# A change to a kernel

A Trainium2 kernel in raw Bass. Each change is traced through the code before it is run; then its result is given, and at the end why.

## The inputs

From the reference program:

~~~python
D_MODEL = 2048
BATCH = 1
SEQ = 256
DEPTH = 1
PLE_DIM = 256
D_MIX = D_MODEL
MLSTM_HEADS = 4
MLSTM_HEAD_DIM = (D_MIX // 2) // MLSTM_HEADS
MLSTM_WIDTH = MLSTM_HEADS * MLSTM_HEAD_DIM
MLSTM_CHUNK = 64
FOX_HEADS = 8
FOX_HEAD_DIM = (D_MIX - MLSTM_WIDTH) // FOX_HEADS
FOX_WIDTH = FOX_HEADS * FOX_HEAD_DIM
FOX_BLOCK = 128
D_FF = ((8 * D_MODEL // 3 + 255) // 256) * 256
CONV_WIDTH = 3
EPS = 1e-6
IN_SIZES = (MLSTM_WIDTH, MLSTM_WIDTH, MLSTM_WIDTH, MLSTM_WIDTH, MLSTM_HEADS, MLSTM_HEADS,
            FOX_WIDTH, FOX_WIDTH, FOX_WIDTH, FOX_HEADS)
IN_TOTAL = sum(IN_SIZES)
D_MIX_2 = D_MODEL
CONV_W = D_MIX_2 // 2
CONV_GROUPS = 16
GLA_HEADS = 4
GLA_DV = D_MIX_2 - CONV_W
HEAD_V = GLA_DV // GLA_HEADS
GLA_DK = GLA_DV // 2
HEAD_K = GLA_DK // GLA_HEADS
GATE_RANK = 16
GATE_TAU = 16
CHUNK = 64
CONV_K = 3
D_FF_2 = 5632
D_IN = 3 * CONV_W + 2 * GLA_DK + 2 * GLA_DV + GATE_RANK
_drawn_inputs = setup_inputs
def setup_inputs(seed=0):
    out = dict(first_inputs(seed))
    for name, value in second_inputs(seed + 1).items():
        if name != "x":
            out[name + "_2"] = value
    return out
def setup_inputs(seed=0):
    import zlib
    import numpy as np
    out = dict(_drawn_inputs(seed))
    spreads = {}
    factors = {'mlstm_out_g': 7.127,
     'fox_q_g': 8.0,
     'fox_k_g': 8.0,
     'ffn_norm_g': 3.949,
     'conv_b': 5.588,
     'ple_norm_g': 200.0,
     'b_mod_2': 4.752,
     'mix_pre_w_2': 12.787,
     'mix_post_w_2': 42.672,
     'gate_w2_2': 3.214,
     'gate_b_2': 200.0,
     'gla_norm_w_2': 200.0,
     'ffn_pre_w_2': 19.517,
     'ffn_post_w_2': 43.632}
    for name, (base, spread) in spreads.items():
        noise = np.random.default_rng([zlib.crc32(name.encode()), seed]).standard_normal(out[name].shape)
        drawn = base * np.exp(spread * noise) if base else spread * noise
        out[name] = __import__('jax').numpy.asarray(drawn.astype(out[name].dtype))
    for name, factor in factors.items():
        out[name] = (out[name] * factor).astype(out[name].dtype)
    return out
~~~

## The kernel

This version passes the check below. Parts that the changes do not touch are left out, as marked.

~~~python
from concourse import bass, mybir
F32 = mybir.dt.float32
F32R = mybir.dt.float32r
I32 = mybir.dt.int32
ALU = mybir.AluOpType
ACT = mybir.ActivationFunctionType
AX_X = mybir.AxisListType.X
P = 128
T = 256
D = 2048
KC = D // P
EPS = 1e-6
STRIP = 512
NB = STRIP // P
GK = 2
RING = 4
MH, MD = 4, 256
FH, FD = 8, 128
GH, GDK, GDV = 4, 128, 256
GATE_TAU = 16.0
D_FF = 5632
FB = D_FF // P
FOX_OUT = MH * MD // P
# ... lines 24 to 28 left out
NORM_CHUNKS = (2, 2, 4, 4, 4)
NORM_WHOLE = 2
# ... lines 31 to 38 left out
PCOL = {}
N_PAR = 0
for _name, _rows in PARAM_ROWS:
    PCOL[_name] = N_PAR
# ... lines 43 to 47 left out
    def __init__(self, pairs, groups, unrolled=False, mod=None, mods=(), mod_first=(), rows=(), late=False, lead=0):
        self.pairs, self.G, self.unrolled, self.late, self.lead = pairs, groups, unrolled, late, lead
        self.rows = range(2 * pairs) if rows == "all" else rows
        self.mod, self.mods, self.mod_first = mod, mods, mod_first
        self.g0, self.n0, self.h0 = Layer.count_g, Layer.count_n, Layer.count_h
# ... lines 53 to 55 left out
    def group(self, i, s, j):
        return i * (2 * self.G) + (self.g0 + s * self.G + j)
# ... lines 58 to 82 left out
        first = self.mod_first[n] if self.mod_first else 0
        at, groups = j - first, self.G - first
# ... lines 85 to 97 left out
def plan_layers():
    Layer.count_g = Layer.count_n = Layer.count_h = 0
    g16, g44 = KC // GK, FB // GK
# ... lines 101 to 107 stand in the diff
        "proj1a": Layer(1, 1, unrolled=True, rows="all"),
        "gate1b": Layer(1, g16, unrolled=True, rows="all"),
# ... lines 110 to 121 left out
    def wait(self):
        self.eng.wait_ge(self.sem, self.n if self.i is None else self.i * self.per + (self.n - self.first * self.per))
    def do(self, ins):
        self.mark(ins)
        self.wait()
    def enter(self, i, per, first=0):
        self.i, self.per, self.first, self.start = i, per, first, self.n
# ... lines 129 to 135 left out
def for_pairs(eng, layer, body, steps=None, per=0, peel=False):
    if layer.unrolled:
        for i in range(layer.pairs):
            body(i)
        return
    if peel:
        body(0, True)
    with eng.Fori(int(peel), layer.pairs) as i:
        if steps:
            steps.enter(i, per, int(peel))
        body(i)
        if steps:
            steps.leave(layer.pairs - int(peel))
def two_block_kernel(nc, a, out):
    layers = plan_layers()
    g16 = KC // GK
# ... lines 152 to 154 left out
    w_in1, w_out1, w_up1, w_down1 = (blocks(a[k][0]) for k in ("w_in", "w_out", "w_up", "w_down"))
# ... lines 156 to 162 left out
    def plain(w, first=0):
# ... lines 164 to 166 left out
    in1_strips = [(FOX0 + e * 1024 + f * STRIP, 32 + e * 8 + f * NB) for f in range(2) for e in range(3)] \
        + [(e * 1024 + f * STRIP, e * 8 + f * NB) for f in range(2) for e in range(3)] \
        + [(3 * 1024 + f * STRIP, 24 + f * NB) for f in range(2)]
    in2_strips = [(3072, 24), (3584, 28), (4096, 32), (4608, 36), (1024, 8), (2048, 16), (1536, 12), (2560, 20),
# ... lines 171 to 181 stand in the diff
        "out2": plain(w_out2), "up2": up(w_up2), "down2": plain(w_down2),
    }
    at = [-(-nc.sbuf_base // 32) * 32]
    place = {}
    def sb(name, shape, dt=F32, over=None, skip=0):
        size = 4
        for n in shape[1:]:
            size *= n
        if over is None:
            offset = at[0]
            at[0] += -(-size // 32) * 32
        else:
            offset = place[over] + skip
        place[name] = offset
        return nc.alloc_sbuf_tensor_at(name, shape, dt, offset=offset)
# ... lines 197 to 199 left out
    xs = sb("xs", [P, KC, 2 * T], F32R)
    z2 = sb("z2", [P, 2, D], over="xs")
    xr = sb("xr", [P, 2, D])
# ... lines 203 to 207 left out
    xf = sb("xf", [P, FH, 2 * T], F32R, over="hs", skip=40 * T * 4)
    cf = [sb(f"cf{k}", [P, NB, 2 * T], F32R, over="hs", skip=blk * T * 4) for k, blk in enumerate((8, 60))]
    par = sb("par", [P, N_PAR + 1])
# ... lines 211 to 214 left out
    conv_tmp = sb("conv_tmp", [P, NB, T], over="mod_w")
    ident = sb("ident", [P, P])
# ... lines 217 to 222 stand in the diff
    table_of = sb("table_of", [P, 1])
    fox_qk_g = sb("fox_qk_g", [P, 1])
    stat = sb("stat", [P, 7, 16])
    gain_turned = sb("gain_turned", [KC, P])
    PS = nc.alloc_psum_tensor("PS", [P, 8, STRIP], F32)
# ... lines 228 to 230 left out
    shifted = mix[:, 0:16, :]
# ... lines 232 to 234 left out
    in1_diag = mixcols(56, T).rearrange("p (t n) -> p t n", t=2)
    square_out = act_out[:, :, :].rearrange("p (t b) n -> p t (b n)", t=2)
    gain_row = half[:, 2:4, :].rearrange("p a n -> p (a n)")
    IN1, FFN1, PLE, MIX2, POST2, FFN2, POSTF = range(7)
# ... lines 239 to 246 left out
    def rstd_of(m, t=None):
        return stat[:, m, 12:14] if t is None else stat[:, m, 12 + t:13 + t]
    def strip_cols(k):
        return slice(k * STRIP, (k + 1) * STRIP)
# ... lines 251 to 262 left out
    w_full = [sem(f"w_full{i}") for i in range(RING)]
    hi_made = sem("hi_made")
    lo_made = sem("lo_made")
    w_used = sem("w_used")
    half_made = sem("half_made")
    evac_done = sem("evac_done")
    mod_full = [sem(f"mod_full{i}") for i in range(MOD_RING)]
# ... lines 270 to 276 stand in the diff
        gain_turned gain_copied gate_rows_stored neg_F_loaded neg_M_loaded neg_FM_loaded
        f_logits f_max f_exp f_probs f_turned f_copied f_out f_ready
# ... lines 279 to 281 left out
    S = {n: sem(n) for n in names}
# ... lines 283 to 290 left out
    CONV_HALF = {7: 0, 9: 1}
    def spare(name, n):
        return 4 * ((layers[name].n0 + n + 1) % 2)
# ... lines 294 to 322 left out
        return ((0, 0), (0, P), (1, 0), (1, T), (2, 0), (2, T), (3, 0), (3, T), (0, 0))[l]
    def x_turned(k):
# ... lines 325 to 330 stand in the diff
    shift_m, scale_m, gate_m, shift_f, scale_f, gate_f = (modT[:, k * KC:(k + 1) * KC] for k in range(6))
    def mod_sums(c0, c1):
        return modT[:, c0:c1], mod_part[:, 0, c0:c1], mod_part[:, 1, c0:c1]
    block = nc.Block()
    with block as block:
        @block.sync
        def _(sp):
# ... lines 338 to 341 left out
            def stream(name):
                layer = layers[name]
                def pair(i):
                    for s in range(2):
                        for j in range(layer.G):
                            slot = layer.slot_int(i, s, j) if layer.unrolled else layer.slot(s, j)
                            if name == "in1a" and s == 0 and j in (0, 2, RING):
                                for k in {0: (0,), 2: (1,), RING: (2, 3)}[j]:
                                    load_x(k)
                            sp.wait_ge(lo_made, layer.group(i, s, j) + 1)
                            sp.dma_start(w_raw[:, slot, :, :], source[name](i, s, j)).then_inc(w_full[slot], 16)
                for_pairs(sp, layer, pair)
# ... lines 354 to 413 left out
        def _(act):
            steps = Steps(act, S["act_step"])
            tally = Tally()
            def wait(name, by=1):
                act.wait_ge(S[name], tally.next(name, by))
# ... lines 419 to 435 left out
            def stream(name, piece=None, side=None, evac=None, opening=None):
                layer = layers[name]
                def pair(i, first=False):
                    for s in range(2):
                        for j in range(layer.G):
                            if layer.lead > 1 and layer.last_strip(i, s):
                                if j == layer.G - layer.lead:
                                    evac(layer, i, s, 0)
                                if j == layer.G - 1:
                                    evac(layer, i, s, 1)
                            elif j == layer.G - 1:
                                if not layer.in_rows(i, s):
                                    copy_half(layer, i, s)
                                elif evac:
# ... lines 450 to 456 stand in the diff
                            if side:
                                side(2 * i + s, j)
                for_pairs(act, layer, pair, peel=piece is not None)
            def all_out(name):
                act.wait_ge(evac_done, 2 + layers[name].end)
            def row_squares(m, k, out=square_out):
                for t in range(2):
                    ins = nc.scalar.activation(out[:, t, :], xr[:, t, strip_cols(k)], ACT.Square, accum_out=part(m, t, k))
                ins.then_inc(S["row_sq"], 1)
            def half_squares(m, t, k, src, made, out=square_out):
                nc.scalar.activation(out[:, t, :], src, ACT.Square, accum_out=part(m, t, k)).then_inc(S[made], 1)
            def post_squares(m, half):
                def evac(layer, i, s, half_strip):
                    k = 2 * i + s
                    bank = 4 * ((layer.n0 + s) % 2)
                    for t in range(2) if half_strip is None else (half_strip,):
                        if half_strip == 0:
                            act.wait_ge(S["row_half"], half)
                        else:
                            act.wait_ge(w_used, layer.group(i, s, layer.G - 1) + 1 + RING)
                        half_squares(m, t, k, PS[:, bank + t, :], "y_sq")
                        if half_strip is not None:
                            std(m, t)
                return evac
# ... lines 481 to 487 left out
            def preload(func):
                steps.wait()
                steps.mark(nc.scalar.activation(table_of[:, :], ones[:, 0:1], func))
            def squares_beside(name, m):
                def side(n, j):
                    if n and j == 2:
                        act.wait_ge(evac_done, layers[name].n0 + n + 2)
                        row_squares(m, n - 1)
                return side
            def std(m, t=None):
                wait("var_made")
                nc.scalar.activation(deviation(m, t), deviation(m, t), ACT.Sqrt).then_inc(S["std_made"], 1)
            def norm_hi(name, gain, shift, q):
                c0, n = sum(NORM_CHUNKS[:q]), NORM_CHUNKS[q]
                wait("xn_turned")
# ... lines 503 to 514 stand in the diff
            def norm_start(name, gain, shift, after):
                norm_hi(name, gain, shift, 0)
# ... lines 517 to 527 stand in the diff
                    nc.scalar.activation(g_hi[:, 4 * k:4 * k + 4, 0:n], raw[:, 4 * k:4 * k + 4, :], ACT.Copy)\
                        .then_inc(S["gate_hi"], 1)
            def gate_half(ps, n):
                wait("gate_ps")
                nc.scalar.activation(act_out[0:n, 0, :], PS[0:n, ps + 3, T:2 * T], ACT.Copy).then_inc(S["gate_half"], 1)
            def log_sigmoid_parts(src, dst, made):
                steps.do(nc.scalar.activation(dst, src, ACT.Abs))
                steps.do(nc.scalar.activation(dst, dst, ACT.Exp, scale=-1.0))
                nc.scalar.activation(dst, dst, ACT.Ln, bias=1.0).then_inc(S[made], 1)
            act.dma_start(par[:, 0:KC], a["params"][:, 0:KC]).then_inc(S["gain_loaded"], 16)
# ... lines 538 to 591 left out
            def mixers1(n, j):
# ... lines 593 to 657 left out
                if n == 9 and j in (4, 6):
                    split_upper(2 * (j - 4), 32 + 2 * (j - 4), xf)
# ... lines 660 to 691 stand in the diff
                        act.wait_ge(evac_done, layer.strip(i, 0) + 3)
                        nc.scalar.activation(act_out[:, :, :], act_out[:, :, :], func).then_inc(S["gelu_made"], 1)
                    if s == 1 and j == at:
                        act.wait_ge(S["h2_made"], i + (base + 1))
                        nc.scalar.activation(hs[:, bass.ds(i * NB, NB), 0:T], half[:, :, :], ACT.Copy).then_inc(S["h2_hi"], 1)
                return piece
            def down_side(up, piece):
                def side(n, j):
# ... lines 700 to 702 left out
            up1_piece = hidden(ACT.Gelu, 1, 0)
# ... lines 704 to 807 left out
            def out2_side(n, j):
                if j == 2:
                    load_gain("out2", n, 0)
                if (n, j) == (2, 1):
# ... lines 812 to 818 stand in the diff
            up2_opening = norm_start("up2", scale_f, shift_f, "out2")
            up2_piece = hidden(ACT.Silu, 4, layers["up1"].pairs)
            stream("up2", piece=up2_piece, opening=up2_opening)
            down2_side = down_side("up2", up2_piece)
            def down2_beside(n, j):
# ... lines 824 to 826 left out
                if j == layers["down2"].G - 8:
# ... lines 828 to 834 stand in the diff
            tally = Tally()
            V = nc.vector
            def wait(name, by=1):
                dve.wait_ge(S[name], tally.next(name, by))
# ... lines 839 to 858 left out
            def stream(name, evac, per=0, piece=None, side=None, opening=None):
                layer = layers[name]
                def pair(i, first=False):
                    for s in range(2):
                        for j in range(layer.G):
                            ps = PS[:, 4 * ((layer.n0 + s) % 2):4 * ((layer.n0 + s) % 2) + NB, :]
                            if layer.lead > 1 and layer.last_strip(i, s):
                                if j == layer.G - layer.lead:
                                    evac(layer, i, s, ps, 0)
                                if j == layer.G - 1:
                                    evac(layer, i, s, ps, 1)
                            elif j == layer.G - 1 and evac:
                                if not layer.in_rows(i, s):
                                    dve.wait_ge(half_made, layer.halved(i, s))
# ... lines 873 to 879 stand in the diff
                            if piece and (s or not first):
                                piece(layer, i if s else i - 1, 1 - s, j)
                            if side:
                                side(2 * i + s, j)
                for_pairs(dve, layer, pair, steps, per, peel=piece is not None)
# ... lines 885 to 890 left out
            def every_block(row):
                return row.rearrange("p (b t) -> p b t", b=1).broadcast_to([P, NB, T])
            def to_listed(strips, rstd=None):
                def evac(layer, i, s, ps, _):
# ... lines 895 to 904 left out
                    elif rstd is None:
                        V.tensor_tensor(mix[:, blk:blk + NB, :], ps[:, :, 0:T], half[:, :, :], ALU.add).then_inc(evac_done, 1)
                    else:
                        steps.do(V.tensor_tensor(half[:, :, :], ps[:, :, 0:T], half[:, :, :], ALU.add))
# ... lines 909 to 925 stand in the diff
            def last_mean(m, t=None):
                if t is None:
                    last, mean = parts(m, 3, 4)[:, :, 0], mean_part(m)
                else:
                    last, mean = part(m, t, 3), stat[:, m, 8 + t:9 + t]
                V.scalar_tensor_tensor(deviation(m, t), last, 1.0 / D, mean, ALU.mult, ALU.add).then_inc(S["var_made"], 1)
            def whole_mean(m, n):
                steps.do(V.tensor_reduce(mean_part(m), parts(m, 0, n), AX_X, ALU.add))
                V.tensor_scalar(deviation(m), mean_part(m), 1.0 / D, EPS, ALU.mult, ALU.add).then_inc(S["var_made"], 1)
            def rstd(m, t=None):
                wait("std_made")
                steps.do(V.reciprocal(rstd_of(m, t), deviation(m, t)))
            def norm_start(name, gain, shift, after):
                def scale(q):
# ... lines 940 to 942 left out
                    ins.then_inc(S["xn_made"], 1)
                def lo(q):
# ... lines 945 to 965 stand in the diff
                scale(3)
                lo(1)
                late_lo(after, 2)
# ... lines 969 to 981 stand in the diff
            def gate_lo(raw, n):
                for k in range(4):
                    wait("gate_hi")
                    V.tensor_tensor(g_lo[:, 4 * k:4 * k + 4, 0:n], raw[:, 4 * k:4 * k + 4, :],
                                    g_hi[:, 4 * k:4 * k + 4, 0:n].bitcast(F32), ALU.subtract).then_inc(S["gate_lo"], 1)
# ... lines 987 to 992 stand in the diff
                for slot in (2 * k, 2 * k + 1):
# ... lines 994 to 996 left out
            def in1_norm(n, j):
                if (n, j) in ((0, 0), (0, 2)):
                    scaled_lo(x_turned(2 + j // 2), "mix_norm_g", 2 + j // 2)
                if (n, j) == (0, 3):
# ... lines 1001 to 1010 stand in the diff
                if (n, j) == (0, 6):
                    wait("rstd_spread")
                    V.tensor_copy(in1_rstd, PS[:, spare("in1a", 0) + 2, 0:T]).then_inc(S["rstd_copied"], 1)
                    wait("rstd_copied")
# ... lines 1015 to 1132 left out
            def mixers1_end(n, j):
                if (n, j) == (0, 1):
                    mlstm_var(spare("out1", 0))
                if (n, j) == (0, 2):
                    mlstm_norm(MH - 1)
# ... lines 1138 to 1154 stand in the diff
                    if lag:
                        ins = V.scalar_tensor_tensor(dst[:, b, lag:T], src[:, b, 0:T - lag], w, dst[:, b, lag:T],
# ... lines 1157 to 1162 left out
            def conv_params(name, first, n_rows, stride):
                src = par[:, PCOL[name]:PCOL[name] + n_rows * stride].rearrange("p (w f) -> p w f", f=stride)
                steps.do(V.tensor_copy(conv_p[:, 0:n_rows, :], src[:, :, bass.ds(first, NB)]))
            def hidden_product(i, base, gate):
                dve.wait_ge(S["gelu_made"], i + (base + 1))
                V.tensor_tensor(half[:, :, :], act_out[:, :, :], gate, ALU.mult).then_inc(S["h2_made"], 1)
            def hidden_lo(i, base):
                dve.wait_ge(S["h2_hi"], i + (base + 1))
                h = hs[:, bass.ds(i * NB, NB), :]
# ... lines 1172 to 1177 stand in the diff
                if s == 0 and j < 2:
                    steps.do(conv(half, act_out, j, bias=True))
                if s == 0 and j == 2:
                    conv(half, act_out, j).then_inc(evac_done, 1)
                if s == 1 and j == 0:
# ... lines 1183 to 1189 stand in the diff
                        piece(layers[up], layers[up].pairs - 1, 1, j)
                return side
# ... lines 1192 to 1212 left out
                    V.tensor_tensor(ps_in[:, :, T:2 * T], turned_in(4 * (layers["gate1a"].n0 % 2) + 2, 1),
                                    ps_in[:, :, 0:T].bitcast(F32), ALU.subtract).then_inc(S["p_ready"], 1)
# ... lines 1215 to 1242 left out
                    V.sem_inc(S["gate_vec_made"], 1)
# ... lines 1244 to 1412 left out
        def _(pe):
            tally = Tally()
            M = nc.tensor.matmul
            def wait(name, by=1):
# ... lines 1417 to 1431 stand in the diff
                            turning = norm and (turn or layer.unrolled and i == 0) and s == 0
# ... lines 1433 to 1436 left out
                            if not apart:
                                pe.wait_ge(lo_made, layer.group(i, s, j) + (1 + RING))
                            if ready is not None and s == 0 and not apart:
                                for n_chunk in range(len(chunks)):
                                    if sum(chunks[:n_chunk]) == GK * j:
                                        pe.wait_ge(S["x_ready"], ready + n_chunk + 1)
# ... lines 1443 to 1449 stand in the diff
                                    M(o, x_hi, w_hi[:, slot, k, :], start=begin, stop=False)
# ... lines 1451 to 1453 left out
                            if layer.in_rows(i, s):
# ... lines 1455 to 1457 left out
                                elif j == layer.G - layer.lead:
                                    for late_j in range(j, layer.G):
                                        pe.wait_ge(lo_made, layer.group(i, s, late_j) + (1 + RING))
                                        ins = rows_half(0, late_j)
# ... lines 1462 to 1468 stand in the diff
                                        for k in range(GK):
# ... lines 1470 to 1484 left out
                                if apart:
# ... lines 1486 to 1494 left out
                                    else:
                                        pe.wait_ge(lo_made, layer.group(i, s, j) + (1 + RING))
                                        all_lo()
                                        pe.wait_ge(S["x_ready"], ready + n_chunk + 1)
# ... lines 1499 to 1504 left out
                                    ins = all_lo()
# ... lines 1506 to 1514 stand in the diff
                wait("xn_made")
                c0, turned = sum(NORM_CHUNKS[:q]), norm_turned(name, q)
# ... lines 1517 to 1519 left out
                ins.then_inc(S["xn_turned"], 1)
            def keep_running(name, n):
                pe.wait_ge(evac_done, layers[name].n0 + 1)
                for _ in range(n):
                    M(PS[:, 4 * (layers[name].n0 % 2) + 1, 0:P], ones[:, :], ident[:, :], start=True, stop=True)
            def turn_strip(name, n, k):
                turned = turned_in(spare(name, n) + 2, 2)
                for b in range(NB):
                    for t in range(2):
                        ins = nc.tensor.transpose(turned[:, b, t * P:(t + 1) * P], xr[:, t, (NB * k + b) * P:(NB * k + b + 1) * P],
                                                  ident[:, :])
                ins.then_inc(S["xn_turned"], 1)
# ... lines 1532 to 1559 left out
            turn_x(0)
# ... lines 1561 to 1566 stand in the diff
                    turn_x(2 + j // 2)
                if (n, j) == (0, 1):
# ... lines 1569 to 1577 stand in the diff
                    pe.wait_ge(evac_done, layers["in1a"].n0 + 3)
# ... lines 1579 to 1676 left out
            def mixers1_end(n, j):
                if (n, j) == (0, 1):
                    pe.wait_ge(evac_done, layers["out1"].n0 + 2)
# ... lines 1680 to 1689 stand in the diff
            def down1_side(n, j):
                after_up("up1", n, j)
# ... lines 1692 to 1704 stand in the diff
                    turned = turned_in(4 * (layers["gate1a"].n0 % 2) + 2, 1)
                    for c in range(2):
                        for t in range(2):
                            ins = nc.tensor.transpose(turned[:, c, t * P:(t + 1) * P], p_rows[:, t, c * P:(c + 1) * P], ident[:, :])
# ... lines 1709 to 1715 stand in the diff
            def mixers2(n, j):
                ps = spare("in2", n)
                if j == 1:
                    pe.wait_ge(evac_done, layers["in2"].n0 + n + 2)
# ... lines 1720 to 1759 left out
                if j == layers["in2"].G - 1:
# ... lines 1761 to 1765 left out
                        wait("g_o")
# ... lines 1767 to 1776 stand in the diff
                    pe.wait_ge(evac_done, 2 + layers["up2"].end)
# ... lines 1778 to 1795 left out
    for at, col, n in ((0, m_gates, MH), (32, m_gates + MH, MH), (64, f_gates, FH)):
# ... lines 1797 to 1815 left out
~~~

## The check

Each version is built for the chip and then run in the instruction-level simulator with its race detector on. The run must end, and the outputs must be finite and agree with the reference within bounds. A version can fail by a data race, a semaphore race, a deadlock, NaN or inf, wrong values, a read of memory that it has not written, or a refusal by the build. The simulator fills memory that was never written with NaN and refuses most reads of bytes that still belong to an earlier tile.

## Change 1, to the kernel above

~~~diff
--- before.py
+++ after.py
@@ -101,7 +101,7 @@
     return {
         "in1a": Layer(1, g16, unrolled=True),
         "in1b": Layer(6, g16, unrolled=True, mod=0, mods=(4, 4, 4, 4, 4, 4, 3, 4, 3, 1, 4, 1), rows=(0, 3, 6, 9)),
-        "out1": Layer(2, g16, unrolled=True, rows="all", late=True, lead=4),
+        "out1": Layer(2, g16, unrolled=True, rows="all"),
         "up1": Layer(11, g16, mod=40),
         "down1": Layer(2, g44, unrolled=True, mod=128, mods=(6, 14, 14, 14), mod_first=(g16, 0, 0, 0), rows="all"),
         "gate1a": Layer(1, g16, unrolled=True, rows="all"),
@@ -171,11 +171,16 @@
                   (0, 0), (512, 4), (5120, 40), (5632, 44)]
     def listed(w, strips):
         return lambda i, s, j: w[:, GK * j:GK * j + GK, strips[2 * i + s][0]:strips[2 * i + s][0] + STRIP]
-    def rotated(w, first):
-        return lambda i, s, j: w[:, (GK * j + first) % KC:(GK * j + first) % KC + GK,
-                                 (2 * i + s) * STRIP:(2 * i + s + 1) * STRIP]
+    def out1_first(n):
+        return FOX_OUT if n < 3 else 0
+    def out1_rows(w):
+        def rows(i, s, j):
+            n = 2 * i + s
+            c = (GK * j + out1_first(n)) % KC
+            return w[:, c:c + GK, n * STRIP:(n + 1) * STRIP]
+        return rows
     source = {
-        "in1a": listed(w_in1, in1_strips), "in1b": listed(w_in1, in1_strips[2:]), "out1": rotated(w_out1, FOX_OUT),
+        "in1a": listed(w_in1, in1_strips), "in1b": listed(w_in1, in1_strips[2:]), "out1": out1_rows(w_out1),
         "up1": up(w_up1),
         "down1": plain(w_down1), "gate1a": plain(w_gate1), "proj1a": plain(w_proj1), "gate1b": plain(w_gate1, 2),
         "proj1b": plain(w_proj1, 2), "in2": listed(w_in2, in2_strips),
@@ -217,6 +222,7 @@
     ones = sb("ones", [P, P])
     causal = sb("causal", [P, P])
     causalT = sb("causalT", [P, P])
+    up1_rstd = sb("up1_rstd", [P, T], over="causal")
     half = sb("half", [P, NB, T])
     act_out = sb("act_out", [P, NB, T])
     conv_p = sb("conv_p", [P, 4, NB])
@@ -270,7 +276,7 @@
     mod_used = sem("mod_used")
     names = """gain_loaded par_loaded c_loaded gate_loaded gate2_loaded p_loaded gw2_loaded consts cleared pad2_zeroed masks_made
         x_turned cact_made row_sq y_sq var_made std_made hn_hi x_ready
-        diag_made rstd_spread rstd_copied xn_made xn_turned row_half row_added gate_rstd gate_vec_made gate_vec_stored gain_row_loaded
+        diag_made rstd_spread rstd_copied xn_made xn_turned row_half gate_rstd gate_vec_made gate_vec_stored gain_row_loaded
         gate_hi gate_lo gate_ps gate_half gate_sum gate_ln gates_ready y_hi
         m_scores m_arg m_masked m_exp m_weighed m_num m_floor m_h m_sq m_ss m_var m_std m_og m_y
         f_sq f_ss f_var f_std f_rstd f_rows f_rows_copied f_rows_stored f_rows_loaded f_normed cols_turned cols_made
@@ -325,6 +331,8 @@
         return turned_in(4 + 2 * (k % 2), 2)
     def turned_in(bank, n):
         return PS[:, bank:bank + n, :].rearrange("p b (e t) -> p (b e) t", t=T)
+    def raw_at(c):
+        return (c + KC // 2) % KC
     def norm_turned(name, q):
         first, n = ((0, 1), (1, 1), (2, 2), (0, 2), (2, 2))[q]
         return turned_in(spare(name, 0) + first, n)
@@ -450,7 +458,7 @@
                                     evac(layer, i, s, None)
                             if not (layer.late and layer.from_end(i, s, j) == 1):
                                 split_hi(layer, i, s, j)
-                            if opening and s == 0 and j < 2 and (first or layer.unrolled and i == 0):
+                            if opening and s == 0 and (first or layer.unrolled and i == 0):
                                 opening(j)
                             if piece and (s or not first):
                                 piece(layer, i if s else i - 1, 1 - s, j)
@@ -503,12 +511,9 @@
                 turned = norm_turned(name, q)
                 for b in range(n):
                     c = c0 + b
-                    if shift is None:
-                        ins = nc.scalar.activation(xs[:, c, 0:T], turned[:, b, :], ACT.Copy, scale=gain[:, c:c + 1])
-                    else:
-                        to = xs[:, c, 0:T] if q < NORM_WHOLE else shifted[:, c, :]
-                        ins = nc.scalar.activation(to, turned[:, b, :], ACT.Identity, scale=gain[:, c:c + 1], bias=shift[:, c:c + 1])
-                if shift is not None and q >= NORM_WHOLE:
+                    to = xs[:, c, 0:T] if q < NORM_WHOLE else shifted[:, c, :]
+                    ins = nc.scalar.activation(to, turned[:, b, :], ACT.Identity, scale=gain[:, c:c + 1], bias=shift[:, c:c + 1])
+                if q >= NORM_WHOLE:
                     steps.do(ins)
                     ins = nc.scalar.activation(xs[:, c0:c0 + n, 0:T], shifted[:, c0:c0 + n, :], ACT.Copy)
                 ins.then_inc(S["hn_hi"], 1)
@@ -517,11 +522,14 @@
                 norm_hi(name, gain, shift, 1)
                 late_hi(after)
                 norm_hi(name, gain, shift, 2)
-                return lambda j: norm_hi(name, gain, shift, 3 + j)
-            def scaled_hi(src, gain, k):
+                def opening(j):
+                    if j < 2:
+                        norm_hi(name, gain, shift, 3 + j)
+                return opening
+            def scaled_hi(src, gain, k, at=int):
                 for b in range(NB):
                     c = NB * k + b
-                    ins = nc.scalar.activation(xs[:, c, 0:T], src[:, b, :], ACT.Copy, scale=par[:, PCOL[gain] + c:PCOL[gain] + c + 1])
+                    ins = nc.scalar.activation(xs[:, at(c), 0:T], src[:, b, :], ACT.Copy, scale=par[:, PCOL[gain] + c:PCOL[gain] + c + 1])
                 ins.then_inc(S["hn_hi"], 1)
             def gate_hi(raw, n):
                 for k in range(4):
@@ -660,32 +668,33 @@
                 if n == 11 and j == 5:
                     act.wait_ge(evac_done, layers["in1b"].n0 + n + 2)
                     nc.scalar.activation(mix[:, 24:28, :], mix[:, 24:28, :], ACT.Sigmoid).then_inc(S["m_og"], 1)
+            def raw_operand_hi(name, n, k):
+                wait("xn_turned")
+                scaled_hi(turned_in(spare(name, n) + 2, 2), "ffn_norm_g", k, raw_at)
             def mixers1_end(n, j):
                 if (n, j) == (0, 2):
                     mlstm_std()
                 if (n, j) == (0, 4):
                     wait("m_y")
                     split_upper(4, 4)
-                if (n, j) == (2, 1):
-                    preload(ACT.Sqrt)
                 squares_beside("out1", FFN1)(n, j)
+                if n and j == 4:
+                    if n == 3:
+                        act.wait_ge(w_used, layers["out1"].group(1, 1, KC // 2 // GK - 1) + 1 + RING)
+                    raw_operand_hi("out1", n, n - 1)
             stream("in1b", side=mixers1)
             act.wait_ge(w_used, RING + layers["in1b"].end_g)
             wait("m_y")
             split_upper(0, 0)
             all_out("in1b")
             nc.scalar.activation(mix[:, 28:32, :], mix[:, 28:32, :], ACT.Sigmoid).then_inc(S["m_og"], 1)
-            def add_squares(layer, i, s, t):
-                if t is None:
-                    return
-                if t:
-                    all_out("out1")
-                else:
-                    wait("row_added")
-                half_squares(FFN1, t, 3, xr[:, t, strip_cols(3)], "row_sq")
-            stream("out1", side=mixers1_end, evac=add_squares)
-            std(FFN1)
-            up1_opening = norm_start("up1", par[:, PCOL["ffn_norm_g"]:PCOL["ffn_norm_g"] + KC], None, "out1")
+            stream("out1", side=mixers1_end)
+            def up1_opening(j):
+                if j == 1:
+                    raw_operand_hi("up1", 0, 3)
+                    row_squares(FFN1, 3)
+                if j == 2:
+                    std(FFN1)
             def hidden(func, at, base):
                 def piece(layer, i, s, j):
                     if s == 0 and j == 4:
@@ -812,7 +821,7 @@
                     preload(ACT.Sqrt)
                 if (n, j) == (3, 5):
                     outer_squares(FFN2, 0)
-            stream("out2", side=out2_side, evac=post_squares(POST2, 3))
+            stream("out2", side=out2_side, evac=post_squares(POST2, 2))
             for k in range(1, 4):
                 outer_squares(FFN2, k)
             std(FFN2)
@@ -828,7 +837,7 @@
                     load_gain("down2", n, 1)
                 if (n, j) == (1, 1):
                     preload(ACT.Sqrt)
-            stream("down2", side=down2_beside, evac=post_squares(POSTF, 4))
+            stream("down2", side=down2_beside, evac=post_squares(POSTF, 3))
         @block.vector
         def _(dve):
             steps = Steps(dve, S["dve_step"])
@@ -873,7 +882,7 @@
                                 evac(layer, i, s, ps, None)
                             if not (layer.late and layer.from_end(i, s, j) <= 2):
                                 split_lo(layer, i, s, j)
-                            if opening and s == 0 and j < 2 and (first or layer.unrolled and i == 0):
+                            if opening and s == 0 and (first or layer.unrolled and i == 0):
                                 opening(j)
                             for m in layer.mod_tiles(i, s, j):
                                 mod_tile(layer, i, m)
@@ -909,17 +918,10 @@
                         V.tensor_tensor(mix[:, blk:blk + NB, :], half[:, :, :], every_block(rstd), ALU.mult)\
                             .then_inc(evac_done, 1)
                 return evac
-            def to_rows(layer, i, s, ps, t):
+            def to_rows(layer, i, s, ps, _):
                 x = xr[:, :, strip_cols(2 * i + s)]
-                if t == 0:
-                    wait("row_half")
-                    V.tensor_tensor(x[:, 0, :], x[:, 0, :], ps[:, 0, :], ALU.add).then_inc(S["row_added"], 1)
-                    return
                 strip_used(layer, i, s)
-                if t is None:
-                    V.tensor_tensor(x, x, ps[:, 0:2, :], ALU.add).then_inc(evac_done, 1)
-                else:
-                    V.tensor_tensor(x[:, 1, :], x[:, 1, :], ps[:, 1, :], ALU.add).then_inc(evac_done, 1)
+                V.tensor_tensor(x, x, ps[:, 0:2, :], ALU.add).then_inc(evac_done, 1)
             def early_mean(m):
                 steps.do(V.tensor_reduce(mean_part(m), parts(m, 0, 3), AX_X, ALU.add))
                 steps.do(V.tensor_scalar(mean_part(m), mean_part(m), 1.0 / D, EPS, ALU.mult, ALU.add))
@@ -945,21 +947,20 @@
                     c0, n = sum(NORM_CHUNKS[:q]), NORM_CHUNKS[q]
                     turned = norm_turned(name, q)
                     wait("hn_hi")
-                    if shift is not None and q >= NORM_WHOLE:
+                    if q >= NORM_WHOLE:
                         V.tensor_tensor(xs[:, c0:c0 + n, T:2 * T], shifted[:, c0:c0 + n, :], xs[:, c0:c0 + n, 0:T].bitcast(F32),
                                         ALU.subtract).then_inc(S["x_ready"], 1)
                         return
-                    if shift is not None:
-                        for b in range(n):
-                            ins = V.tensor_scalar(shifted[:, c0 + b, :], xs[:, c0 + b, 0:T].bitcast(F32), shift[:, c0 + b:c0 + b + 1], None,
-                                                  ALU.subtract)
-                        steps.do(ins)
+                    for b in range(n):
+                        ins = V.tensor_scalar(shifted[:, c0 + b, :], xs[:, c0 + b, 0:T].bitcast(F32), shift[:, c0 + b:c0 + b + 1], None,
+                                              ALU.subtract)
+                    steps.do(ins)
                     for b in range(n):
                         c = c0 + b
-                        less = shifted[:, c, :] if shift is not None else xs[:, c, 0:T].bitcast(F32)
-                        ins = V.scalar_tensor_tensor(xs[:, c, T:2 * T], turned[:, b, :], gain[:, c:c + 1], less, ALU.mult, ALU.subtract)
+                        ins = V.scalar_tensor_tensor(xs[:, c, T:2 * T], turned[:, b, :], gain[:, c:c + 1], shifted[:, c, :],
+                                                     ALU.mult, ALU.subtract)
                     ins.then_inc(S["x_ready"], 1)
-                m = {"up1": FFN1, "in2": MIX2, "up2": FFN2}[name]
+                m = {"in2": MIX2, "up2": FFN2}[name]
                 for q in range(3):
                     scale(q)
                 lo(0)
@@ -969,13 +970,16 @@
                 scale(4)
                 lo(2)
                 late_lo(after, 1)
-                return lambda j: lo(3 + j)
-            def scaled_lo(src, gain, k):
+                def opening(j):
+                    if j < 2:
+                        lo(3 + j)
+                return opening
+            def scaled_lo(src, gain, k, at=int):
                 wait("hn_hi")
                 for b in range(NB):
                     c = NB * k + b
-                    ins = V.scalar_tensor_tensor(xs[:, c, T:2 * T], src[:, b, :], par[:, PCOL[gain] + c:PCOL[gain] + c + 1],
-                                                 xs[:, c, 0:T].bitcast(F32), ALU.mult, ALU.subtract)
+                    ins = V.scalar_tensor_tensor(xs[:, at(c), T:2 * T], src[:, b, :], par[:, PCOL[gain] + c:PCOL[gain] + c + 1],
+                                                 xs[:, at(c), 0:T].bitcast(F32), ALU.mult, ALU.subtract)
                 ins.then_inc(S["x_ready"], 1)
             def pcols(name, n=KC):
                 return par[:, PCOL[name]:PCOL[name] + n]
@@ -987,6 +991,11 @@
             def gate_add(ps, n):
                 wait("gate_half")
                 steps.do(V.tensor_tensor(mix[0:n, 72, :], PS[0:n, ps + 3, 0:T], act_out[0:n, 0, :], ALU.add))
+            def rstd_diag(m):
+                rstd(m)
+                for t in range(2):
+                    ins = V.tensor_scalar(in1_diag[:, t, :], ident[:, :], rstd_of(m, t), None, ALU.mult)
+                ins.then_inc(S["diag_made"], 1)
             wait("gain_loaded", 16)
             for k in range(2):
                 scaled_lo(x_turned(k), "mix_norm_g", k)
@@ -1001,10 +1010,7 @@
                     wait("row_sq", 2)
                     whole_mean(IN1, 2)
                 if (n, j) == (0, 4):
-                    rstd(IN1)
-                    for t in range(2):
-                        ins = V.tensor_scalar(in1_diag[:, t, :], ident[:, :], rstd_of(IN1, t), None, ALU.mult)
-                    ins.then_inc(S["diag_made"], 1)
+                    rstd_diag(IN1)
                 if (n, j) == (1, 0):
                     gate_lo(g_raw, GATES)
                     dve.wait_ge(S["gate_lo"], 4)
@@ -1138,17 +1144,26 @@
                     mlstm_gate(1)
                 if (n, j) == (0, 3):
                     split_rest(4, 4)
-                if (n, j) == (3, 4):
+                if n and j == 4:
+                    scaled_lo(turned_in(spare("out1", n) + 2, 2), "ffn_norm_g", n - 1, raw_at)
+                if (n, j) == (3, 6):
                     wait("row_sq", 3)
                     early_mean(FFN1)
             wait("cact_made")
             stream("in1b", to_listed(in1_strips[2:], in1_rstd), side=mixers1)
             split_rest(0, 0)
             stream("out1", to_rows, side=mixers1_end)
-            wait("row_sq", 2)
-            last_mean(FFN1)
-            rstd(FFN1)
-            up1_opening = norm_start("up1", pcols("ffn_norm_g"), None, "out1")
+            def up1_opening(j):
+                if j == 1:
+                    scaled_lo(turned_in(spare("up1", 0) + 2, 2), "ffn_norm_g", 3, raw_at)
+                    wait("row_sq")
+                    last_mean(FFN1)
+                if j == 3:
+                    rstd_diag(FFN1)
+                if j == 5:
+                    wait("rstd_spread")
+                    V.tensor_copy(up1_rstd[:, :], PS[:, spare("up1", 0), 0:T]).then_inc(S["rstd_copied"], 1)
+                    wait("rstd_copied")
             def conv(src, dst, lag, bias=False):
                 for b in range(NB):
                     w = conv_p[:, 2 - lag, b:b + 1]
@@ -1172,6 +1187,9 @@
                 V.tensor_tensor(h[:, :, T:2 * T], half[:, :, :], h[:, :, 0:T].bitcast(F32), ALU.subtract).then_inc(evac_done, 1)
             def join_halves(layer, i, s, ps, _):
                 steps.do(V.tensor_tensor(half[:, :, :], ps[:, :, 0:T], half[:, :, :], ALU.add))
+            def join_scaled(layer, i, s, ps, _):
+                join_halves(layer, i, s, ps, _)
+                steps.do(V.tensor_tensor(half[:, :, :], half[:, :, :], every_block(up1_rstd[:, :]), ALU.mult))
             def up1_piece(layer, i, s, j):
                 if s == 0 and j == 0:
                     conv_params("conv_w", i * NB, 4, FB)
@@ -1183,7 +1201,7 @@
                     hidden_product(i, 0, half[:, :, :])
                 if s == 1 and j == 2:
                     hidden_lo(i, 0)
-            stream("up1", join_halves, 5, up1_piece, opening=up1_opening)
+            stream("up1", join_scaled, 7, up1_piece, opening=up1_opening)
             def down_side(up, piece):
                 def side(n, j):
                     if n == 0 and j < layers[up].G:
@@ -1417,15 +1435,16 @@
                 pe.wait_ge(S[name], tally.next(name, by))
             def all_out(name):
                 pe.wait_ge(evac_done, 2 + layers[name].end)
-            operands_before = {"in1a": 0, "up1": KC // NB, "in2": 2 * (KC // NB) + len(NORM_CHUNKS),
-                               "up2": 2 * (KC // NB) + 2 * len(NORM_CHUNKS)}
-            def stream(name, x, ready=None, first=0, chunks=(4, 4, 4, 4), side=None, norm=False):
+            operands_before = {"in1a": 0, "in2": 3 * (KC // NB),
+                               "up2": 3 * (KC // NB) + len(NORM_CHUNKS)}
+            def stream(name, x, ready=None, first=None, chunks=(4, 4, 4, 4), side=None, norm=False, opening=None):
                 layer = layers[name]
                 last_k = layer.G * GK - 1
                 def pair(i, turn=False):
                     for s in range(2):
                         bank = 4 * ((layer.n0 + s) % 2)
                         n = layer.strip(i, s)
+                        c_first = first(2 * i + s) if first else 0
                         pe.wait_ge(evac_done, n + 1)
                         for j in range(layer.G):
                             slot = layer.slot_int(i, s, j) if layer.unrolled else layer.slot(s, j)
@@ -1443,7 +1462,7 @@
                             def rows_half(t, j):
                                 slot = layer.slot_int(i, s, j)
                                 for k in range(GK):
-                                    c = (GK * j + k + first) % (layer.G * GK)
+                                    c = (GK * j + k + c_first) % (layer.G * GK)
                                     x_hi, x_lo = (x(c)[:, e * T + t * P:e * T + (t + 1) * P] for e in range(2))
                                     o = PS[:, bank + t, :]
                                     begin, end = (j, k) == (0, 0), (j, k) == (layer.G - 1, GK - 1)
@@ -1462,7 +1481,7 @@
                                     ins.then_inc(S["row_half"], 1)
                                 ins = rows_half(1, j)
                             if not layer.in_rows(i, s):
-                                cs = [(GK * j + k + first) % (layer.G * GK) for k in range(GK)]
+                                cs = [GK * j + k for k in range(GK)]
                                 begin, end = j == 0, j == layer.G - 1
                                 def high_by(part):
                                     for b in range(NB):
@@ -1506,9 +1525,11 @@
                             ins.then_inc(w_used, 1)
                             if turning and j in (1, 2):
                                 turn_normed(name, 2 + j)
+                            if opening and turn and s == 0:
+                                opening(j)
                             if side:
                                 side(2 * i + s, j)
-                for_pairs(pe, layer, pair, peel=norm)
+                for_pairs(pe, layer, pair, peel=norm or opening is not None)
             def blocks_of(tile):
                 return lambda c: tile[:, c, :]
             def turn_normed(name, q):
@@ -1561,6 +1582,10 @@
             for _ in range(10):
                 M(PS[:, 0, 0:P], ones[:, :], ident[:, :], start=True, stop=True)
             turn_x(1)
+            def spread_rstd(bank):
+                for t in range(2):
+                    ins = M(PS[:, bank, t * P:(t + 1) * P], ones[:, :], in1_diag[:, t, :], start=True, stop=True)
+                ins.then_inc(S["rstd_spread"], 1)
             def in1_norm(n, j):
                 ps = spare("in1a", n)
                 if n == 0 and j in (0, 2):
@@ -1569,9 +1594,7 @@
                     wait("consts", 2)
                 if (n, j) == (0, 6):
                     wait("diag_made")
-                    for t in range(2):
-                        ins = M(PS[:, ps + 2, t * P:(t + 1) * P], ones[:, :], in1_diag[:, t, :], start=True, stop=True)
-                    ins.then_inc(S["rstd_spread"], 1)
+                    spread_rstd(ps + 2)
                 if (n, j) == (0, 7):
                     wait("rstd_copied")
                 if (n, j) == (1, 2):
@@ -1680,10 +1703,24 @@
                     mlstm_sum_squares(spare("out1", 0))
                 if (n, j) == (0, layers["out1"].G - 1):
                     pe.wait_ge(S["m_var"], MH)
+                if n and j == 3:
+                    pe.wait_ge(evac_done, layers["out1"].n0 + n + 2)
+                    if n > 1:
+                        pe.wait_ge(S["x_ready"], 8 + n - 1)
+                    turn_strip("out1", n, n - 1)
             stream("in1b", blocks_of(xs), side=mixers1)
-            stream("out1", lambda c: xf[:, c - FOX_OUT, :] if c >= FOX_OUT else xs[:, c, :], ready=4, first=FOX_OUT, side=mixers1_end)
-            keep_running("up1", 8)
-            stream("up1", blocks_of(xs), ready=8, chunks=NORM_CHUNKS, norm=True)
+            stream("out1", lambda c: xf[:, c - FOX_OUT, :] if c >= FOX_OUT else xs[:, c, :], ready=4, first=out1_first, side=mixers1_end)
+            def up1_opening(j):
+                if j == 0:
+                    all_out("out1")
+                    pe.wait_ge(S["x_ready"], 8 + 3)
+                    turn_strip("up1", 0, 3)
+                if j == 4:
+                    wait("diag_made")
+                    spread_rstd(spare("up1", 0))
+                if j == 7:
+                    wait("rstd_copied")
+            stream("up1", lambda c: xs[:, raw_at(c), :], ready=8, opening=up1_opening)
             def after_up(up, n, j):
                 if n == 0 and GK * (j + 1) == FB - NB:
                     pe.wait_ge(evac_done, 2 + layers[up].end)
@@ -1692,13 +1729,13 @@
                 if n and j == 3:
                     pe.wait_ge(evac_done, layers["down1"].n0 + n + 2)
                     if n > 1:
-                        pe.wait_ge(S["x_ready"], 13 + n - 1)
+                        pe.wait_ge(S["x_ready"], 12 + n - 1)
                     turn_strip("down1", n, n - 1)
             stream("down1", blocks_of(hs), side=down1_side)
             def gate1a_side(n, j):
                 if (n, j) == (0, 0):
                     all_out("down1")
-                    pe.wait_ge(S["x_ready"], 13 + 3)
+                    pe.wait_ge(S["x_ready"], 12 + 3)
                     turn_strip("gate1a", 0, 3)
                 if (n, j) == (0, 4):
                     wait("p_loaded", 16)
@@ -1709,7 +1746,7 @@
                     ins.then_inc(S["p_turned"], 1)
                 if (n, j) == (0, 7):
                     wait("p_ready")
-            stream("gate1a", blocks_of(xs), ready=13, side=gate1a_side)
+            stream("gate1a", blocks_of(xs), ready=12, side=gate1a_side)
             stream("proj1a", blocks_of(ps_in))
             stream("gate1b", blocks_of(xs))
             stream("proj1b", blocks_of(ps_in))
@@ -1767,10 +1804,10 @@
                     if n in GLA_NORM:
                         pe.wait_ge(S["g_var"], GLA_NORM[n] + 1)
             keep_running("in2", 15)
-            stream("in2", blocks_of(xs), ready=17, chunks=NORM_CHUNKS, side=mixers2, norm=True)
-            stream("out2", lambda c: cf[c // NB][:, c % NB, :] if c < 2 * NB else xs[:, c, :], ready=22)
+            stream("in2", blocks_of(xs), ready=16, chunks=NORM_CHUNKS, side=mixers2, norm=True)
+            stream("out2", lambda c: cf[c // NB][:, c % NB, :] if c < 2 * NB else xs[:, c, :], ready=21)
             keep_running("up2", 26)
-            stream("up2", blocks_of(xs), ready=26, chunks=NORM_CHUNKS, norm=True)
+            stream("up2", blocks_of(xs), ready=25, chunks=NORM_CHUNKS, norm=True)
             def down2_side(n, j):
                 after_up("up2", n, j)
                 if (n, j) == (0, 9):
~~~

### Trace

1. Diff, in order.
- `out1` loses `late=True, lead=4`.
- `out1_rows`/`out1_first` pick weight rows per strip: start at chunk 8 for n<3, at 0 for n=3.
- `up1_rstd` [P,T] goes over `causal`.
- `row_added` goes; `raw_at` comes in.
- `opening` is called for all j of the first strip.
- `norm_hi`/`norm_start` lose the `shift is None` arm.
- `scaled_hi`/`scaled_lo` take `at`.
- `mixers1_end` on ACT, DVE and PE turns and scales strips 0 to 2 of x during out1.
- `up1_opening` is written anew on the three engines: strip 3, the mean, `rstd_diag`, and the spread into PSUM.
- `row_half` thresholds fall to 2 and 3.
- `join_scaled` multiplies by `up1_rstd`; the step count goes from 5 to 7.
- PE `stream` takes `first` as a function and `opening`. `ready` constants become 8, 12, 16, 21, 25.
- `keep_running("up1", 8)` goes.

2. `x_ready` totals. in1a gives 4 and out1's operand reaches 8. up1 now adds one per strip, 4, giving 12. gate1a adds 4, giving 16. in2 adds 5, giving 21. out2's operand adds 4, giving 25. The constants 12, 16, 21, 25 match. `operands_before` counts `hn_hi`: in1a 4 + up1 4 + gate1a 4 = 12 = `3 * (KC // NB)`, then +5 for up2. This matches.

3. `row_half`. Out1 with `lead=0` no longer reaches `elif j == layer.G - layer.lead`, since 8 is not a j. The total falls by one, and 3 to 2 and 4 to 3 follow. DVE's `wait("row_half")` in `to_rows` left with its block, and so did both sides of `row_added`.

4. DVE steps per up1 pair. Before: `conv_params` 1, two conv steps, two `join_halves` = 5. Two multiplications are added = 7. This agrees with `stream("up1", join_scaled, 7, ...)`.

5. Does the raw operand overwrite xs that out1 still reads? `raw_at`: strip 0 goes to chunks 8..11, strip 1 to 12..15, strip 2 to 0..3, strip 3 to 4..7. Out1 reads xs only for c<8. Chunks 8..15 were last read by in1b, before the transposes on PE. For strip 2, n=3 starts at c=0 and ACT waits for `w_used` of group(1,1,3), which covers c=0..7. The weights follow the same order through `out1_first(3)=0`. Strip 3 waits for a transpose after out1. In up1, `xs[:, raw_at(c), :]` pairs with weight row c. The order closes.

6. Cycle in the opening? DVE j=3 makes the diagonal after ACT j=2's `std(FFN1)`, which waits for DVE j=1's `last_mean`. PE j=4 spreads, DVE j=5 copies, and PE waits at j=7. PE's x_ready wait of 12 falls at j=6, and DVE's strip 3 work at j=1 needs no later PE group. The evacuation that reads `up1_rstd` is at DVE j=7, after `wait("rstd_copied")`. No cycle appears.

7. PSUM banks of the transposes. Let out1's `n0` be even, so up1's `n0` is even too (4 strips later).
- out1 n=3 (s=1) accumulates in banks 4 and 5.
- `turn_strip("out1", 3, 2)` writes `spare("out1",3)+2` = 4*((0+3+1)%2)+2 = banks 2 and 3.
- ACT reads them at (3,4) in `raw_operand_hi`, and DVE reads them at (3,4) in `scaled_lo(turned_in(spare("out1", n) + 2, 2), ...)`.
- up1 strip 0 has `bank = 4 * ((layer.n0 + s) % 2)` = 0. It is not a row layer, since `Layer(11, g16, mod=40)` gives no rows, so its matmuls fill NB=4 banks, 0..3, from j=0.

So up1's first matmuls write the banks that ACT and DVE read for strip 2. What orders the two?

8. Waits of PE between that transpose and up1's j=0.
- After (3,3), out1's groups 4..7 wait only on `lo_made` for those groups.
- At up1 strip 0, `pe.wait_ge(evac_done, n + 1)`: by `all_out` = 2+end, n+1 means strip n-2, which is out1 n=2. DVE did that evacuation at (2,7), before (3,4).
- j=0, `pe.wait_ge(S["x_ready"], ready + n_chunk + 1)` = 9: strip 0's low half only. Strip 2's is 11.
- `lo_made` for up1 group 0 depends on when DVE splits that group.

9. How far ahead does DVE split? The body of `split_lo` is left out, but the passing version fixes the lead. There, DVE at j=G-4=4 of the last strip ran `evac(..., 0)` and waited for `row_half` before its own split of step 4. PE raised `row_half` only after `for late_j in range(j, layer.G)` with `lo_made` for groups 4..7. So steps 0..3 must already have split through group 7: the lead is at least 4, and RING=4 slots allow no more. Hence step j splits group j+4, and up1's group 0 is split at DVE (3,4).

10. Inside one j, DVE runs `split_lo(layer, i, s, j)` first and `side(2 * i + s, j)` last. The `lo_made` for up1 group 0 is raised before `scaled_lo` of strip 2 is issued. ACT likewise has `split_hi` before `side`, so its strip 2 reads are not covered by that split either. The wait therefore does not cover these reads.

11. Does the new opening close it? `up1_opening(0)` has `all_out("out1")` and `pe.wait_ge(S["x_ready"], 8 + 3)`, exactly the needed value. But `if opening and turn and s == 0: opening(j)` stands after `ins.then_inc(w_used, 1)`, so it runs after j=0's matmuls into banks 0..3. Only group 1 onward is protected. The removed `keep_running` waited for no more than `n0 + 1`, the same value.

12. Could the hidden `apart` branch help? Its printed lines wait for `ready + n_chunk + 1`, again 9 at j=0. down1 to gate1a has the same shape but does not collide: gate1a is a row layer on banks +0 and +1, while the transposed strip sits in +2 and +3. The same holds from n=2 to n=3 inside out1. Of these, only up1 spans all four.

13. The Trainium skill's PSUM page says that a TensorE write and a ScalarE or VectorE read in one bank and quadrant need a semaphore between them, since the chip neither arbitrates nor stalls. Here there is none, and an overtaken read would also see overwritten values.

14. Remaining places. The strip 3 transpose goes to banks 6 and 7 after `all_out("out1")`. The spread goes to bank 4 at j=4, and strip s=1 starts after `rstd_copied` and x_ready 12. `up1_rstd` takes 1024 bytes, that is `causal` and `causalT`. Whether block 2 reads those masks unchanged stands in left-out lines. If it does, the run fails, but later. `in1_diag` lies past xf (blocks 40..55) at mix column 56. The operands of the new instructions are legal: at most one PSUM tensor input each.

15. Weighing. The counts and the deadlock paths close. The missing order between ACT/DVE reads of out1's transposed strip 2 (banks +2, +3) and up1's group 0 matmuls does not. It comes before any masks question. The forecast is a race reported on PSUM at the start of up1. The residual doubt is the hidden split code and whatever waits stand in the left-out PE lines.

Verdict before the run: it fails with a data race (chance of passing: 24 in 100).

### Result

The version failed with a data race.

~~~text
PsumBankConflict: PSUM bank conflict (core 0): PE WRITE(PS) and the earlier Activation READ(PS) both use PSUM bank 2, partitions 0-31, and nothing orders them: the earlier instruction is Activation instruction #280 and engine PE is only synchronized with Activation instructions through #278.
Prior Instruction I-2143 : ACT Activation out=[dt.float32r@xs_52_set+512:[[8192, 128], [1, 256]]] in=[dt.float32@PS_set+1280:[[4096, 128], [1, 256]], 0, dt.float32@par_63_set+25:[[689, 128], [1, 1]], 0] func=ActivationFunctionType.Copy 
Current Instruction I-9210 :  PE Matmult out=[dt.float32@PS_set+1024:[[4096, 128], [1, 512]]] in=[dt.float32r@xs_52_set+4096:[[8192, 128], [1, 512]], dt.float32r@w_hi_50_set+256:[[4096, 128], [1, 128]]] start_tensor_calc=True stop_tensor_calc=False tile_size=(128, 128) tile_position=(0, 0) 
~~~

## Trying a fix

Steps 7 to 11 found this fault. PE's matmul into `PS_set+1024`, bank 2, belongs to up1's group 0; ACT #280 reads `PS_set+1280` for chunk 9 of strip 2, while PE knows ACT only through #278. PE needs `x_ready` 11 before `stream("up1", ...)`.

~~~diff
--- before.py
+++ after.py
@@ -1721,4 +1721,5 @@
                 if j == 7:
                     wait("rstd_copied")
+            pe.wait_ge(S["x_ready"], 8 + 3)
             stream("up1", lambda c: xs[:, raw_at(c), :], ready=8, opening=up1_opening)
             def after_up(up, n, j):
~~~

DVE raises the eleventh `x_ready` after its own reads of banks 2 and 3 and after `hn_hi`, so the wait covers ACT too. Those reads belong to out1's step (3, 4) and need of PE only the transpose at (3, 3) and the groups up to (3, 4), so no cycle arises. No count changes. The main doubt is `up1_rstd` over `causal` and `causalT`, which left-out lines of block 2 may still read. Chance of passing: 73 in 100.

The patched version passed the check.

The run confirms that waiting for `x_ready` 11 before up1 orders strip 2's readers; the patched version was not run on a chip. The patch cures the fault and gives up only the overlap of up1's group 0 with those reads. The wait for 11 left in `up1_opening(0)` is now redundant. The doubt about the masks under `up1_rstd` did not show in this check.

## Why change 1 failed

The rule is the one on the Trainium skill's PSUM page, which the check applies by bank and partitions: accesses by two engines to one bank and quadrant need a semaphore between them. By that page the chip does not arbitrate. An overlap raises `PSUM_COLLISION` with wrong reads, and a late read gets overwritten data.

Before the change, x was turned for up1 through `norm_turned`, which starts at `spare("up1", 0)`, in the banks that up1's first strip does not fill.

The trace in hindsight. The forecast was right. Steps 7, 8 and 11 decided it, and they hold. The message settles the even `n0` assumed in step 7 and shows that the left-out PE lines of step 12 hold no saving wait. Step 9's four-group lead was inferred around the left-out split code; PE being synchronized only through Activation #278 is consistent with it. The DVE read of the same banks is likely unordered too, but the message names only the Activation one. Step 14's doubt about the masks under `up1_rstd` is answered for the simulator by the patched version, which keeps that overlay.

To carry over. When a layer's operand preparation, with its PSUM reads, is moved into the previous layer, compare its banks with all banks of the next layer's first strip, and check that a wait for those readers precedes the first matmul into a bank that both use, and does not stand in a hook called after it.
